# A change to a kernel

A Trainium2 kernel in Tile. Each change is traced through the code before it is run; then its result is given, and at the end why.

## The inputs

From the reference program:

~~~python
D_MODEL = 1024
BATCH = 1
SEQ = 2048
DEPTH = 1
CHUNK = 64
D_MIX = D_MODEL
EPS = 1e-6
NEG = -1e30
ATT_HEAD_DIM = 64
D_ATT = D_MIX // 4
ATT_HEADS = D_ATT // ATT_HEAD_DIM
ATT_LEFT_CHUNKS = 8
ATT_BAND = (ATT_LEFT_CHUNKS + 1) * CHUNK
MAX_REL = 128
N_REL = 2 * MAX_REL + 1
D_ML = D_MIX // 2
ML_HEADS = 4
ML_HEAD_DIM = D_ML // ML_HEADS
ML_CONV = 4
D_CONV = D_MIX - D_ATT - D_ML
CONV_WIDTH = 31
IN_SIZES = (D_ATT, D_ATT, D_ATT, D_ATT,
            D_ML, D_ML, D_ML, D_ML, D_ML,
            ML_HEADS, ML_HEADS,
            D_CONV, D_CONV, D_CONV)
D_IN = 4 * D_ATT + 5 * D_ML + 2 * ML_HEADS + 3 * D_CONV
kernel_name = "hybrid_chunk_attn_mlstm_conformer_conv"
_first_inputs = setup_inputs
_narrow_inputs = setup_inputs
~~~

The reference program's inputs, by name, type and shape:

~~~text
x: float32 [1, 2048, 1024]
norm_g: float32 [1, 1024]
w_in: float32 [1, 1024, 4360]
att_q_g: float32 [1, 64]
att_k_g: float32 [1, 64]
att_rel_bias: float32 [1, 4, 257]
ml_qk_conv_w: float32 [1, 4, 1024]
ml_qk_conv_b: float32 [1, 1024]
ml_b_i: float32 [1, 4]
ml_b_f: float32 [1, 4]
ml_out_g: float32 [1, 512]
cv_dw_w: float32 [1, 31, 256]
cv_dw_b: float32 [1, 256]
cv_ln_g: float32 [1, 256]
cv_ln_b: float32 [1, 256]
w_out: float32 [1, 1024, 1024]
~~~

## The kernel

This version passes the check below. Parts that the changes do not touch are left out, as marked.

~~~python
import collections
from contextlib import ExitStack
import concourse.bass as bass
import concourse.tile as tile
from concourse import mybir
from concourse.masks import make_identity
from concourse._compat import with_exitstack
F32 = mybir.dt.float32
F32R = mybir.dt.float32r
AF = mybir.ActivationFunctionType
ALU = mybir.AluOpType
AX = mybir.AxisListType
P = 128
S = 2048
D = 1024
TQ = 512
NQ = S // TQ
NB = TQ // P
KT = D // P
CS = 0.25 * 128.0 ** -0.5
# ... lines 21 to 31 stand in the diff
PLAN = ([("kv", TM, 8)] + [(f"c{a}{j}", CM, 2) for j in range(2) for a in "ba"]
# ... lines 33 to 42 stand in the diff
for _n, _k, _c in PLAN:
    PIECES[_n] = list(range(_at, _at + _c))
    _at += _c
NPIECE = _at
GATED = set(PIECES["qg"])
def order_of(q):
    return [f"out{i}" for i in range(8)] if q == NQ else (LATER if q else FIRST) + TAIL
LOG = None
@with_exitstack
def kernel_body(ctx: ExitStack, tc: tile.TileContext, x, xT, wp, wq, norm_g, qg, kg, bias, far,
                       mcw, mcb, gb, ml_g, cvw, cvb, ln_g, ln_b, out):
    nc = tc.nc
    PE, V, A, G = nc.tensor, nc.vector, nc.scalar, nc.gpsimd
    free = {"V": 0.0, "A": 0.0, "G": 0.0, "D": 0.0}
    wrote, read, grain = {}, {}, {}
    class Pool:
        def __init__(self, name, bufs, space=None):
            self.bufs, self.rings = bufs, {}
            self.pool = ctx.enter_context(tc.tile_pool(name=name, bufs=bufs, **({"space": space} if space else {})))
        def old(self, tag, bufs=None):
            ring = self.rings.get(tag, [])
            bufs = bufs or self.bufs
            return max([v for k, v in ends[ring[-bufs]].items()] + [0.0]) if len(ring) >= bufs else 0.0
        def tile(self, shape, dt, name, tag, bufs=None, cut=None, **k):
            t = self.pool.tile(shape, dt, name=name, tag=tag, **({"bufs": bufs} if bufs else {}), **k)
            n = t.tensor.name
            ends[n] = {"old": self.old(tag, bufs)}
            wrote[n, -1] = ends[n]["old"]
            if cut:
                grain[n] = cut
            self.rings.setdefault(tag, []).append(n)
            return t
    ends = collections.defaultdict(dict)
    const = Pool("const", 1)
    wpool = Pool("wpool", 2)
# ... lines 78 to 80 left out
    sl = Pool("sl", 2)
    sm = Pool("sm", 3)
    ps_mm = Pool("ps_mm", 2, bass.MemoryType.PSUM)
    ps_s = Pool("ps_s", 1, bass.MemoryType.PSUM)
    ps_t = Pool("ps_t", 2, bass.MemoryType.PSUM)
    ps_o = Pool("ps_o", 1, bass.MemoryType.PSUM)
    def ctile(shape, name, dt=F32):
# ... lines 88 to 102 stand in the diff
    mhalf = ctile([P, 16], "mhalf")
    G.memset(mhalf, -0.5)
    gx = ctile([P, KT], "gx")
# ... lines 106 to 120 left out
        dma(out=gqk, in_=qg.partition_broadcast(P))
        dma(out=kg_t, in_=kg.partition_broadcast(P))
        V.scalar_tensor_tensor(out=gqk, in0=gqk, scalar=0.125, in1=kg_t, op0=ALU.mult, op1=ALU.mult)
        dma(out=cvw_t, in_=cvw)
        V.tensor_scalar_mul(cvw_t, cvw_t, 0.5)
        dma(out=cvb_t, in_=cvb)
        dma(out=bias_t, in_=bias.rearrange("h p k -> p h k"))
        dma(out=far_t, in_=far.partition_broadcast(P))
        G.memset(bias_t[0:64, :, 192:256], NEG)
        dma(out=gb_t, in_=gb.partition_broadcast(P))
        dma(out=mcw_t, in_=mcw)
        dma(out=mcb_t, in_=mcb)
        dma(out=mlg, in_=ml_g)
        V.tensor_scalar_mul(mlg, mlg, 0.5)
        dma(out=lng, in_=ln_g)
        dma(out=lnb, in_=ln_b)
# ... lines 137 to 154 left out
    clk = {"t": 0.0, "tap": 0.0}
# ... lines 156 to 168 left out
    def busy(*aps):
        return max([max(read.get(k, 0.0), wrote.get(k, 0.0)) for ap in aps for k in keys(ap)]
                   + [wrote.get((ap.tensor.name, -1), 0.0) for ap in aps] + [0.0])
# ... lines 172 to 186 left out
    class Engine:
        def __init__(self, eng, key):
            self.eng, self.key = eng, key
        def __getattr__(self, name):
            fn = getattr(self.eng, name)
            def call(*a, **k):
                i = fn(*a, **k)
                aps = [v for v in a if isap(v)]
                out_ = [k["out"]] if "out" in k else aps[:1]
                aps = aps if "out" in k else aps[1:]
                acc = [k["accum_out"]] if isap(k.get("accum_out")) else []
# ... lines 198 to 217 left out
    V, A, G = Engine(V, "V"), Engine(A, "A"), Engine(G, "G")
    def dma(out, in_):
        start = max(clk["t"], rdy(in_), busy(out), free["D"])
        free["D"] = start + 4 * size(out) * out.shape[0] / 330e3
        was_read(in_, free["D"] + 1.0)
        was_written(out, free["D"] + 2.2)
        nc.sync.dma_start(out=out, in_=in_)
# ... lines 225 to 244 left out
    def spawn(gen, wait=0.0):
        c = {"g": gen, "r": clk["t"] + wait, "done": False}
        chains.append(c)
        return c
    def step(c):
        try:
            d = next(c["g"])
            c["r"] = clk["t"] + d if isinstance(d, (int, float)) else rdy(*d)
        except StopIteration:
            c["done"] = True
            chains.remove(c)
    def pace():
        while taps and free["V"] <= clk["t"] and clk["t"] - clk["tap"] >= TAP:
            clk["tap"] = clk["t"]
            fn, i = taps.pop(0)
            fn(i)
    def tick():
        for c in list(chains):
            if not c["done"] and c["r"] <= clk["t"]:
                step(c)
# ... lines 265 to 270 stand in the diff
                    if not c["done"]:
                        step(c)
                pace()
            else:
                t = min([c["r"] for c in chains] + ([until] if until is not None else []))
                if taps and free["V"] < t:
                    t = min(t, max(free["V"], clk["tap"] + TAP) + 0.01)
                stall(max(t, clk["t"] + 0.01), what)
                pace()
    def need(*aps, what=""):
        t = max([rdy(*aps)] + [wrote.get((ap.tensor.name, -1), 0.0) for ap in aps])
        if t > clk["t"]:
            wait_for(lambda: clk["t"] >= t, what or aps[0].tensor.name, t)
# ... lines 284 to 299 left out
    seq = [i for q, u in order for i in PIECES[u]]
    fresh = [i not in seq[:j] for j, i in enumerate(seq)]
    kept = {}
    ready = {}
    st = {"raw": 0, "next": 0, "used": 0, "at": 0, "lag": 0}
    raws = {}
    late = []
    box = {}
    def cols(i):
        return 528 if i in GATED else 512
    ring = []
    def ring_free():
        return len(ring) < WB or ring[-WB]()
    def new_w(i, j):
        flat = wpool.tile([P, 1056], F32R, name=f"w_{i}", tag="w", bufs=WB)
# ... lines 315 to 331 stand in the diff
    def feeder():
        while st["next"] < len(seq):
            j = st["next"]
            i = seq[j]
            raw_fetch()
            while late and rdy(late[0][1]) <= clk["t"]:
                keep(*late.pop(0))
            if not ring_free():
                yield 0.1
            elif not fresh[j]:
# ... lines 342 to 345 left out
                dma(out=f(w), in_=f(kept[i]))
                ready[j] = w
                st["next"] += 1
            elif j not in raws or rdy(raws[j]) > clk["t"] or free["A"] > clk["t"] + 1.0:
                yield 0.1
            else:
                w = new_w(i, j)
                raw = raws.pop(j)
# ... lines 354 to 359 stand in the diff
    def spent(n=1):
        for _ in range(n):
            ready.pop(st["used"])
            st["used"] += 1
    def next_unit(name):
        q, u = order[st["at"]]
        assert u == name, (u, name)
        st["at"] += 1
        return u
    def piece(j):
        wait_for(lambda: j in ready, "piece")
        need(ready[j])
# ... lines 372 to 378 stand in the diff
        ps = ps_mm.tile([P, 512], F32, name=f"pmm_{u}", tag="mm")
# ... lines 380 to 387 stand in the diff
        n = 264 if gated else 512
        step_ = 2 if gated else 1
        j0 = st["used"]
        ps = ps_new(u)
        c = slice(b * P, (b + 1) * P)
        i = 0
        for k in range(KT):
            w = piece((st["used"] if b == NB - 1 else j0 + k // step_))
            w = w[:, :, (k % step_) * n:(k % step_ + 1) * n] if gated else w
            need(xt[:, :, k, c])
            for s_, m_ in PASS:
                mm(ps[:, 0:n], xt[:, s_, k, c], w[:, m_, :], i == 0, i == 3 * KT - 1)
# ... lines 400 to 404 left out
    def cm(xt, u, ks=None):
        next_unit(u)
        ps = ps_new(u)
        i = 0
        for k in range(KT):
            w = piece(st["used"]).rearrange("p a (k c) -> p a k c", k=4)
            if ks is not None:
                wait_for(lambda: k in ks, f"{u} k{k}")
            need(xt[:, :, k, :])
            for s_, m_ in PASS:
                mm(ps, w[:, s_, k % 4, :], xt[:, m_, k, :], i == 0, i == 3 * KT - 1)
                i += 1
                tick()
            if k % 4 == 3:
                spent()
        return ps
    def split_to(mt, k, src):
        A.copy(out=mt[:, 0, k, :], in_=src)
        yield (mt[:, 0, k, :],)
        V.tensor_tensor(out=mt[:, 1, k, :], in0=src, in1=f(mt[:, 0, k, :]), op=ALU.subtract)
    done = set()
    def x_first(xt):
        rs = sm.tile([P, NB], F32, name="xrs", tag="xrs", bufs=2)
        ss = sm.tile([P, 2 * NB], F32, name="xss", tag="xss", bufs=1)
        xs = [io.tile([P, D], F32, name="xs", tag="io", padded_shape=[P, 1056]) for _ in range(2)]
        big = io.tile([P, 2, D], F32, name="xbig", tag="og", bufs=1, cut=D)
        xs += [big[:, i, :] for i in range(2)]
        for b in range(NB):
# ... lines 433 to 439 stand in the diff
            t = xs[b]
            yield (t,)
# ... lines 442 to 454 stand in the diff
            for hk in range(2):
                yield from bank_wait()
                pt, pt_ = bank("pxt")
# ... lines 458 to 473 stand in the diff
            yield max(0.0, busy(big) - clk["t"])
            for i in range(2):
                dma(out=big[:, i, :], in_=x[q * TQ + (b + i) * P:q * TQ + (b + i + 1) * P, :])
            for i in range(2):
                t = big[:, i, :]
                while rdy(t) > clk["t"] or ps_s.old("s") > clk["t"]:
                    yield max(0.05, max(rdy(t), ps_s.old("s")) - clk["t"])
                dump = ps_s.tile([P, D], F32, name="pdump", tag="s")
                A.activation(out=dump, in_=t, func=AF.Square, accum_out=ss[:, b + i:b + i + 1])
        yield (ss,)
# ... lines 484 to 490 stand in the diff
        yield from bank_wait()
# ... lines 492 to 506 stand in the diff
                t = xk[k - 2]
                yield (t, rb)
                yield max(0.0, busy(xt[:, 0, k - 2, :]) - clk["t"])
# ... lines 510 to 544 stand in the diff
    def do_kv(q, xt):
        next_unit("kv")
        cs = []
        for b in range(NB):
# ... lines 549 to 583 stand in the diff
        pend = []
        items = []
        qc = None
        att = [spawn(scores(q, items, pend)), spawn(attend(q, pend, ao))]
# ... lines 588 to 593 stand in the diff
        qb = q * NB + b
        n = min(qb + 1, 5)
        r0 = (qb + 1 - n) % 8
# ... lines 597 to 604 left out
        pss = ps_s.tile([P, 1024], F32, name="pss", tag="s")
        o_ = off
        for (c_, w_) in pieces:
# ... lines 608 to 614 stand in the diff
        if n == 5:
            V.memset(pss[64:128, off:off + 64], NEG)
        if lo:
            nf = sm.tile([P, 1], F32, name="nf", tag="nf")
            V.tensor_tensor_reduce(out=pr[:, 0:lo], in0=pss[:, off:off + lo],
# ... lines 620 to 622 left out
        V.tensor_tensor_reduce(out=pr[:, lo:nk], in0=pss[:, off + lo:off + nk],
                               in1=bias_t[:, h, 256 - nk + lo:256],
                               scale=-1.0, scalar=first, op0=ALU.add, op1=ALU.min, accum_out=nm)
        return pr, nm, n, qb
    def scores(q, items, pend):
        for i in range(4 * NB):
            while not items or len(pend) >= DEPTH:
# ... lines 630 to 639 stand in the diff
            spawn(soft(entry, pr[:, 0:n * P], nm, li))
    def soft(entry, pr, nm, li):
        yield (nm, pr)
        A.activation(out=pr, in_=pr, func=AF.Exp, scale=-1.0, bias=nm, accum_out=li)
        yield (li, pr)
        V.reciprocal(out=li, in_=li)
        V.tensor_scalar(out=pr, in0=pr, scalar1=li, scalar2=None, op0=ALU.mult)
        entry["ok"] = True
    def attend(q, pend, ao):
        pair = []
        for i in range(4 * NB):
            while not pend or not pend[0]["ok"]:
                yield 0.15
            e = pend[0]
            pr, n, qb, b_, h_ = e["pr"], e["n"], e["qb"], e["b"], e["h"]
# ... lines 655 to 661 stand in the diff
                yield from bank_wait()
                pt, pt_ = bank("ptp")
                for t in range(a0, a1):
                    tp(pt[:, t - a0, :], pr[:, t * P:(t + 1) * P])
                if eng is A:
                    A.copy(out=pT[:, a0:a1, :], in_=pt[:, 0:a1 - a0, :])
                else:
# ... lines 669 to 674 stand in the diff
                for t in range(n):
                    for hh in range(2):
# ... lines 677 to 682 stand in the diff
    def do_v(q, xt, vt):
        next_unit("v")
        for b in range(NB):
            ps = tm(xt, "v", b)
            A.copy(out=vt[:, :, b, 0:128], in_=ps.rearrange("p (h c) -> p h c", h=4))
            ps_done(ps)
    def gates(q, gt, FR, dd, cols, dec):
        fr = gt[:, 4:8, :].rearrange("p h b -> p (h b)")
# ... lines 691 to 696 stand in the diff
        yield (z,)
        V.tensor_scalar(out=z2, in0=z, scalar1=2.0, scalar2=None, op0=ALU.add)
        V.reciprocal(out=z2, in_=z2)
        V.tensor_tensor(out=z, in0=z, in1=z2, op=ALU.mult)
        V.tensor_tensor(out=z2, in0=z, in1=z, op=ALU.mult)
        V.tensor_scalar(out=pp, in0=z2, scalar1=1.0 / 17, scalar2=None, op0=ALU.mult)
        for j in (15, 13, 11, 9, 7, 5, 3):
            V.scalar_tensor_tensor(out=pp, in0=pp, scalar=1.0 / j, in1=z2, op0=ALU.add, op1=ALU.mult)
        V.scalar_tensor_tensor(out=pp, in0=pp, scalar=1.0, in1=z, op0=ALU.add, op1=ALU.mult)
        V.tensor_scalar(out=z, in0=fr, scalar1=0.0, scalar2=None, op0=ALU.min)
# ... lines 707 to 717 stand in the diff
        V.tensor_tensor_scan(out=rb, data0=rf, data1=zrow, initial=0.0, op0=ALU.add, op1=ALU.add)
        V.tensor_tensor(out=rc, in0=rc, in1=rb, op=ALU.subtract)
        V.tensor_tensor_scan(out=rcm, data0=rc, data1=rc, initial=NEG, op0=ALU.max, op1=ALU.max)
        yield (rcm, rb)
        yield from bank_wait()
        pt, pt_ = bank("ptr")
        tp(pt[0:1, 0, 0:NR], rcm[:, 127:128], NR)
        tp(pt[0:1, 0, NR:2 * NR], rb[:, 127:128], NR)
        row = sm.tile([1, 5, NR], F32, name="row", tag="row", bufs=1)
        V.tensor_copy(out=row[:, 0:2, :], in_=pt[0:1, 0, 0:2 * NR].rearrange("p (a b) -> p a b", a=2))
# ... lines 728 to 735 left out
        V.tensor_copy(out=m0.rearrange("p (h b) -> p h b", h=4), in_=mst[:, :, 0:NB])
        nx = row[:, 4, :]
        V.tensor_tensor(out=nx, in0=row[:, 0, :], in1=m0, op=ALU.max)
        V.tensor_scalar(out=nx, in0=nx, scalar1=-1.0, scalar2=None, op0=ALU.mult)
        dr = row[:, 2, :]
        V.tensor_tensor(out=dr, in0=m0, in1=nx, op=ALU.add)
        A.activation(out=dr, in_=dr, func=AF.Exp)
        yield (row,)
        dma(out=dd, in_=dr)
        dma(out=dec, in_=dd[0, :].partition_broadcast(P))
        yield from bank_wait()
        pt, pt_ = bank("ptc")
        tp(pt[0:NR, 0, 0:1], m0, 1)
        tp(pt[0:NR, 0, 1:2], nx, 1)
# ... lines 750 to 756 stand in the diff
        A.activation(out=rf, in_=rc, func=AF.Exp, bias=col[:, 1:2])
        yield (R2,)
        dma(out=FR, in_=R2)
        V.tensor_tensor(out=rb, in0=R2[:, 0, :], in1=rb, op=ALU.subtract)
        A.activation(out=rb, in_=rb, func=AF.Exp)
        yield (R,)
        yield from bank_wait()
        pt, pt_ = bank("ptw")
        for i, r in enumerate((rc, rf, rb)):
# ... lines 766 to 771 stand in the diff
    def do_o(q, xt):
        next_unit("o")
        og = io.tile([P, NB, 512], F32, name="og", tag="og", bufs=1, cut=P)
        for b in range(NB):
            ps = tm(xt, "o", b)
            A.activation(out=og[:, b, :], in_=ps, func=AF.Tanh, scale=0.5)
            ps_done(ps)
# ... lines 779 to 788 stand in the diff
        for j in range(3):
            V.scalar_tensor_tensor(out=acc, in0=raw[:, j:j + 512], scalar=mcw_t[:, i, j:j + 1], in1=acc,
                                   op0=ALU.mult, op1=ALU.add)
        G.tensor_copy(out=mch[:, i, :], in_=raw[:, 512:515])
        yield (acc,)
# ... lines 794 to 806 stand in the diff
        yield (dt, cols)
        for b in range(NB):
            V.scalar_tensor_tensor(out=dt[:, b, :], in0=dt[:, b, :], scalar=cols[:, 0, h, b:b + 1],
# ... lines 810 to 816 stand in the diff
        yield (k2,)
        yield from bank_wait()
        pk, pk_ = bank("pk")
        for b in range(NB):
            tp(pk[:, b, :], k2[:, b * P:(b + 1) * P])
        V.tensor_tensor(out=kw, in0=pk, in1=cols[:, 1, h, :].unsqueeze(2).to_broadcast([P, NB, P]),
                        op=ALU.mult)
        shut(pk_)
        while "q2" not in hb or "og" not in box:
            yield 0.5
        q2 = hb["q2"]
        og = box["og"]
        yield (q2, dt, iw)
        yield from bank_wait()
        pS, pS_ = bank("pS")
        for b in range(NB):
            c = slice(b * P, (b + 1) * P)
            mm(pS[:, b, :], k2[:, c], q2[:, c], True, True)
        V.scalar_tensor_tensor(out=dt, in0=pS, scalar=CS, in1=dt, op0=ALU.mult, op1=ALU.mult)
# ... lines 836 to 842 stand in the diff
            c = slice(b * P, (b + 1) * P)
            vv = vt[:, h, b, :]
            yield (dt, iw, kw, cst[h])
            while ps_o.old("o") > clk["t"] or rdy(dt, iw, kw, cst[h]) > clk["t"]:
                yield max(0.05, max(ps_o.old("o"), rdy(dt, iw, kw, cst[h])) - clk["t"])
            pp = ps_o.tile([P, 2, 256], F32, name="pp", tag="o")
            pu, ph = pp[:, 0, :], pp[:, 1, :]
            mm(pu[:, 0:129], kw[:, b, :], vv, True, True)
            mm(ph[:, 0:129], dt[:, b, :], vv, True, False)
            mm(ph[:, 0:129], iw[:, c], cst[h], False, True)
            V.scalar_tensor_tensor(out=cst[h], in0=cst[h], scalar=dec[:, h * NB + b:h * NB + b + 1],
                                   in1=pu[:, 0:129], op0=ALU.mult, op1=ALU.add)
            rd = sm.tile([P, 1], F32, name="rd", tag="rd")
            em = cols[:, 2, h, b:b + 1]
            V.tensor_scalar(out=rd, in0=ph[:, 128:129], scalar1=-1.0, scalar2=em, op0=ALU.mult, op1=ALU.max)
            V.scalar_tensor_tensor(out=rd, in0=ph[:, 128:129], scalar=em, in1=rd, op0=ALU.max, op1=ALU.max)
            V.reciprocal(out=rd, in_=rd)
            hm = og[:, b, hs]
# ... lines 861 to 867 stand in the diff
        yield (rs,)
        for b in range(NB):
            A.activation(out=og[:, b, hs], in_=og[:, b, hs], func=AF.Copy, scale=rs[:, b:b + 1])
        hb["want"] = True
        while ("z", h) not in box:
            yield 0.3
        yield (og[:, :, hs],)
        yield from bank_wait()
        pt, pt_ = bank("pto")
        for b in range(NB):
            tp(pt[:, b, :], og[:, b, hs])
        gz = box.pop(("z", h))
        V.scalar_tensor_tensor(out=gz, in0=pt.rearrange("p a b -> p (a b)"), scalar=mlg[:, h:h + 1], in1=gz,
                               op0=ALU.mult, op1=ALU.mult)
        shut(pt_)
# ... lines 883 to 904 stand in the diff
        ua = io.tile([P, 1056], F32, name="cvu", tag="io", cut=544)
        u = ua[:, 0:544]
        acc = ua[:, 544:1056]
# ... lines 908 to 913 stand in the diff
            A.activation(out=acc, in_=u[:, CW - 1:CW + 511], func=AF.Identity, scale=cvw_t[:, j, CW - 1:CW],
                         bias=cvb_t[:, j:j + 1])
            yield (acc,)
            taps.extend([(tap, i) for i in range(CW - 1)])
            box["taps", j] = True
        def tap(i):
            V.scalar_tensor_tensor(out=acc, in0=u[:, i:i + 512], scalar=cvw_t[:, j, i:i + 1], in1=acc,
                                   op0=ALU.mult, op1=ALU.add)
        spawn(first())
        return acc, u
    def ln_chain(convs, mt):
        while taps or not box.get(("taps", 1)) or not box.get(("taps", 0)):
            yield 0.5
        box.pop(("taps", 0))
# ... lines 928 to 931 left out
        for b in range(NB):
            yield from bank_wait()
# ... lines 934 to 942 left out
            rs = sm.tile([P, 1], F32, name="brs", tag="brs")
# ... lines 944 to 948 left out
        for j in range(2):
            while ("cz", j) not in box:
                yield 0.3
            yield (y[0], y[1])
            yield from bank_wait()
# ... lines 954 to 958 left out
            A.activation(out=t, in_=pt, func=AF.Tanh, scale=lng[:, j:j + 1], bias=lnb[:, j:j + 1])
            A.activation(out=u, in_=pt, func=AF.Identity, scale=lng[:, j:j + 1], bias=lnb[:, j:j + 1])
# ... lines 961 to 972 stand in the diff
        ps_done(ps)
        box[key] = t
    def att_gate(g, ps, ao):
# ... lines 976 to 1000 stand in the diff
    init_state()
    xks = None
    lnc = None
    for q in range(NQ):
        convs, heads, att, kdeps, gc = [], [], [], [], None
# ... lines 1006 to 1012 stand in the diff
                kdeps = do_kv(q, xt)
            elif u[:2] == "cb":
                if lnc:
                    wait_for(lambda: lnc["done"])
                convs.append(do_conv(q, xt, int(u[2]), xks))
            elif u == "qg":
                gt = sm.tile([P, 8, NB], F32, name="gt", tag="gt", bufs=1)
                ao = io.tile([P, 2, TQ], F32, name="ao", tag="ao", bufs=1)
                att = do_qg(q, xt, gt, ao, kdeps)
                cols_ = sm.tile([P, 3, 4, NB], F32, name="cols", tag="cols", bufs=2)
                dec = sm.tile([P, 4 * NB], F32, name="dec", tag="dec", bufs=2)
                FR = dram.tile([4 * NB, 2, P], F32, name="fr", tag="fr", bufs=2)
                dd = dram.tile([1, 4 * NB], F32, name="dd", tag="dd", bufs=2)
                gc = spawn(gates(q, gt, FR, dd, cols_, dec))
            elif u == "v":
                vt = io.tile([P, 4, NB, 129], F32, name="vt", tag="vt", bufs=1)
                G.memset(vt.rearrange("p h b c -> p (h b) c")[:, :, 128:129], 1.0)
                do_v(q, xt, vt)
            elif u == "o":
# ... lines 1032 to 1037 stand in the diff
                if h == 0:
                    box["mT"] = (xtile(f"mT_{q}"), q, set())
                heads.append(do_head(q, xt, h, vt, gc, cols_, dec, FR, heads[-1] if heads else None))
                if h == 3:
                    lnc = spawn(ln_chain(convs, box["mT"]))
            elif u[0] == "z":
                hb = heads[int(u[1])]
                wait_for(lambda: "want" in hb, u)
                step(spawn(gate(cm(xt, u), "gz", ("z", int(u[1])))))
            elif u[:2] == "cz":
                step(spawn(gate(cm(xt, u), "cz", (u[:2], int(u[2])))))
            elif u[:2] == "az":
# ... lines 1050 to 1062 stand in the diff
def _columns():
    import numpy as np
    o = np.cumsum([0, 256, 256, 256, 256, 512, 512, 512, 512, 512, 4, 4, 256, 256, 256])
    aq, ak, av, az, mq, mk, mv, mo, mz, mi, mf, ca, cb, cz = (int(v) for v in o[:14])
    r = np.arange
    c = {"kv": r(ak, ak + 512), "qg": np.concatenate([r(aq, aq + 256), r(mi, mi + 8)]), "v": r(mv, mv + 512),
         "o": r(mo, mo + 512)}
    for h in range(4):
        for n, b in (("mk", mk), ("mq", mq), ("z", mz)):
            c[f"{n}{h}"] = r(b + P * h, b + P * h + P)
    for j in range(2):
        for n, b in (("cb", cb), ("ca", ca), ("cz", cz), ("az", az)):
            c[f"{n}{j}"] = r(b + P * j, b + P * j + P)
    return c
def kernel(**inputs):
# ... lines 1078 to 1087 left out
    wp = np.zeros((NPIECE, P, 512), np.float32)
    for n, kind, _ in PLAN:
        w = w_out[:, :, P * int(n[3:]):P * int(n[3:]) + P] if n.startswith("out") else w_in[:, :, sel[n]]
        if n == "qg":
            wq = w.reshape(4, 2, P, 264).transpose(0, 2, 1, 3).reshape(4, P, 528)
# ... lines 1093 to 1118 left out
    for name, a in arrays.items():
        a = np.ascontiguousarray(a)
        feed[f"in_{name}"] = a
        args.append(nc.dram_tensor(f"in_{name}", a.shape, _mybir.dt.from_np(a.dtype),
                                   kind="ExternalInput").ap())
    args.append(nc.dram_tensor("out_0", (D, S), F32, kind="ExternalOutput").ap())
# ... lines 1125 to 1128 left out
~~~

## The check

Each version is built for the chip and then run in the instruction-level simulator with its race detector on. The run must end, and the outputs must be finite and agree with the reference within bounds. A version can fail by a data race, a semaphore race, a deadlock, NaN or inf, wrong values, a read of memory that it has not written, or a refusal by the build. The simulator fills memory that was never written with NaN and refuses most reads of bytes that still belong to an earlier tile. Tile gives a tile its slot at its first write; tiles of one tag take their slots in the order in which the code first writes them, while other ready work may be reordered; a deadlock over slots is found when the kernel is built.

## Change 1, to the kernel above

~~~diff
--- before.py
+++ after.py
@@ -21,11 +21,11 @@
 EPS = 1e-6
 NEG = -1e30
 CW = 31
-WB = 12
-LAG = 5
-XB, HB, AB, MB = 5, 4, 2, 1
-PTB, QSB, PRB = 2, 1, 3
+WB = 10
+LAG = 4
 DEPTH = 3
+SLOTS = {"X": (5, 512), "W": (4, 528), "H": (5, 512), "A": (2, 512), "M": (1, 516), "Q": (1, 768), "B": (2, 256), "R": (3, 640),
+         "T": (2, 640)}
 TAP = 1.2
 SEM = 0.12
 TM, CM = "tm", "cm"
@@ -33,10 +33,10 @@
         + [("qg", TM, 4), ("v", TM, 8), ("o", TM, 8)]
         + [(f"{n}{h}", CM, 2) for n in ("mk", "mq", "z") for h in range(4)]
         + [(f"{n}{j}", CM, 2) for n in ("az", "cz") for j in range(2)] + [(f"out{i}", CM, 2) for i in range(8)])
-FIRST = ["kv", "cb0", "ca0", "cb1", "ca1", "qg", "v", "o"]
-LATER = ["out0", "out1", "out2", "cb0", "ca0", "out3", "kv", "out4", "cb1", "ca1", "qg", "out5", "v", "out6", "o",
-         "out7"]
-TAIL = ["mk0", "mq0", "mk1", "mq1", "z0", "mk2", "mq2", "z1", "mk3", "mq3", "z2", "az0", "az1", "z3", "cz0", "cz1"]
+FIRST = ["kv", "cb0", "ca0", "cb1", "ca1", "qg", "v", "mk0", "mq0", "o", "mk1", "mq1"]
+LATER = ["out0", "out1", "out2", "cb0", "ca0", "out3", "kv", "out4", "cb1", "ca1", "qg", "out5", "v", "mk0", "mq0", "o",
+         "out6", "mk1", "mq1", "out7"]
+TAIL = ["z0", "mk2", "mq2", "z1", "mk3", "mq3", "az0", "az1", "z2", "cz0", "cz1", "z3"]
 KIND = {n: k for n, k, _ in PLAN}
 PIECES = {}
 _at = 0
@@ -88,15 +88,35 @@
         return const.tile(shape, dt, name=name, tag=name)
     def f(ap):
         return ap.bitcast(F32)
-    def slot(name, n, dt=F32, tag="H"):
-        return sl.tile([P, n], dt, name=name, tag=tag, bufs={"X": XB, "H": HB, "A": AB, "M": MB}[tag],
-                       padded_shape=[P, 516 if tag == "M" else 512])
+    in_use = {t: [] for t in SLOTS}
+    def can(tag):
+        u = in_use[tag]
+        return len(u) < SLOTS[tag][0] or u[-SLOTS[tag][0]] is None
+    def slot(name, n, dt=F32, tag="X"):
+        assert can(tag), (name, tag)
+        bufs, words = SLOTS[tag]
+        t = sl.tile([P, n], dt, name=name, tag=tag, bufs=bufs, padded_shape=[P, words])
+        in_use[tag].append(t.tensor.name)
+        return t
+    def drop(*aps):
+        for ap in aps:
+            for u in in_use.values():
+                if ap.tensor.name in u:
+                    u[u.index(ap.tensor.name)] = None
+    def take(name, n, dt=F32, tag="X"):
+        while not can(tag):
+            yield 0.1
+        return slot(name, n, dt, tag)
+    def grab(name, n, dt=F32, tag="X"):
+        wait_for(lambda: can(tag), f"slot {name}")
+        return slot(name, n, dt, tag)
     def xtile(name):
         return xpool.tile([P, 2, KT, TQ], F32R, name=name, tag="xT", cut=TQ)
     ident_0 = slot("ident_0", P)
     make_identity(nc, ident_0)
     ident_r = ctile([P, P], "ident_r", F32R)
     V.tensor_copy(out=ident_r, in_=ident_0)
+    drop(ident_0)
     ident = f(ident_r)
     ones = ctile([P, P], "ones")
     G.memset(ones, 1.0)
@@ -265,6 +285,7 @@
         pace()
     def wait_for(cond, what="", until=None):
         while not cond():
+            assert clk["t"] < 4000.0, what
             run = [c for c in chains if c["r"] <= clk["t"]]
             if run:
                 for c in run:
@@ -315,17 +336,15 @@
         ring.append(lambda: j < st["used"] and (not fresh[j] or i in kept))
         return flat[:, 0:2 * cols(i)].rearrange("p (a c) -> p a c", a=2)
     def raw_fetch():
-        while st["raw"] < min(len(seq), st["next"] + st["lag"]) and ring_free():
+        while st["raw"] < min(len(seq), st["next"] + st["lag"]):
             j = st["raw"]
             if fresh[j]:
-                flat = wpool.tile([P, 1056], F32, name=f"rw_{j}", tag="w", bufs=WB, cut=528)
-                ring.append(lambda: st["next"] > j + 1)
-                for a in range(2):
-                    i = seq[j + a]
-                    raw = flat[:, a * 528:a * 528 + cols(i)]
-                    dma(out=raw, in_=wq[i - PIECES["qg"][0]] if i in GATED else wp[i])
-                    raws[j + a] = raw
-            st["raw"] += 2
+                if not can("W"):
+                    return
+                i = seq[j]
+                raws[j] = slot(f"rw_{j}", cols(i), tag="W")
+                dma(out=raws[j], in_=wq[i - PIECES["qg"][0]] if i in GATED else wp[i])
+            st["raw"] += 1
     def keep(i, w):
         kept[i] = dram.tile([P, 2, cols(i)], F32R, name=f"wk_{i}", tag=f"wk_{i}")
         dma(out=f(kept[i]), in_=f(w))
@@ -354,6 +373,7 @@
                 (V.tensor_copy if j < 8 and j % 2 else A.copy)(out=w[:, 0], in_=raw)
                 (V if j < 8 and j % 2 == 0 else G).tensor_tensor(out=w[:, 1], in0=raw, in1=f(w[:, 0]),
                                                                  op=ALU.subtract)
+                drop(raw)
                 ready[j] = w
                 late.append((i, w))
                 st["next"] += 1
@@ -372,7 +392,7 @@
         return ready[j]
     held = []
     def ps_new(u):
-        wait_for(lambda: len(held) < 2, f"evac before {u}")
+        wait_for(lambda: len(held) < 2 or held[-2] is None, f"evac before {u}")
         t = ps_mm.old("mm")
         if t > clk["t"]:
             wait_for(lambda: clk["t"] >= t, f"evac before {u}", t)
@@ -380,8 +400,7 @@
         held.append(ps.tensor.name)
         return ps
     def ps_done(ps):
-        assert held[0] == ps.tensor.name
-        held.pop(0)
+        held[held.index(ps.tensor.name)] = None
     PASS = ((0, 0), (0, 1), (1, 0))
     def tm(xt, u, b):
         gated = u == "qg"
@@ -433,7 +452,7 @@
             dma(out=xs[b], in_=x[b * P:(b + 1) * P, :])
             if b == 0:
                 dma(out=gx, in_=norm_g)
-            st["lag"] = (4, 6, 8, 8)[b]
+            st["lag"] = (2, 3, 4, 4)[b]
             raw_fetch()
         st["lag"] = LAG
         for b in range(NB):
@@ -442,13 +461,15 @@
             dump = ps_s.tile([P, D], F32, name="pdump", tag="s")
             A.activation(out=dump[:, 0:512], in_=t[:, 0:512], func=AF.Square, scale=1.0 / 32,
                          accum_out=ss[:, 2 * b:2 * b + 1])
-            V.scalar_tensor_tensor(out=slot("xsq", 512), in0=t[:, 512:D], scalar=1.0 / D, in1=t[:, 512:D],
+            sq = yield from take("xsq", 512)
+            drop(sq)
+            V.scalar_tensor_tensor(out=sq, in0=t[:, 512:D], scalar=1.0 / D, in1=t[:, 512:D],
                                    op0=ALU.mult, op1=ALU.mult, accum_out=ss[:, 2 * b + 1:2 * b + 2])
             G.tensor_scalar(out=rs[:, b:b + 1], in0=ss[:, 2 * b:2 * b + 1], scalar1=ss[:, 2 * b + 1:2 * b + 2],
                             scalar2=EPS, op0=ALU.add, op1=ALU.add)
             G.tensor_tensor(out=rs[:, b:b + 1], in0=rs[:, b:b + 1], in1=mhalf[:, 0:1], op=ALU.pow)
             yield (rs,)
-            dg = slot("dg", 512, tag="X")[:, 0:P]
+            dg = yield from take("dg", P)
             A.activation(out=dg, in_=ident, func=AF.Copy, scale=rs[:, b:b + 1])
             yield (dg,)
             c = slice(b * P, (b + 1) * P)
@@ -458,16 +479,21 @@
                 for k in range(4):
                     mm(pt[:, k, :], t[:, (4 * hk + k) * P:(4 * hk + k + 1) * P], dg, True, True)
                 ks = slice(4 * hk, 4 * hk + 4)
-                xb = slot("xb", 512, tag="X").rearrange("p (a b) -> p a b", a=4)
+                xb = (yield from take("xb", 512)).rearrange("p (a b) -> p a b", a=4)
                 V.tensor_tensor(out=xb, in0=pt, in1=gx[:, ks].unsqueeze(2).to_broadcast([P, 4, P]), op=ALU.mult)
                 shut(pt_)
                 A.copy(out=xt[:, 0, ks, c], in_=xb)
                 V.tensor_tensor(out=xt[:, 1, ks, c], in0=xb, in1=f(xt[:, 0, ks, c]), op=ALU.subtract)
+                drop(xb)
+            drop(dg)
             done.add((0, b))
             if b == 1:
                 yield 0.1
                 load_consts()
-    def x_stat(q, rs):
+    def x_stat(q, rs, heads):
+        while not all(hb["c"]["done"] for hb in heads):
+            yield 0.3
+        box.pop("og", None)
         ss = sm.tile([P, NB], F32, name="xss4", tag="xss4", bufs=1)
         big = io.tile([P, 2, D], F32, name="xbig", tag="og", bufs=1, cut=D)
         for b in range(0, NB, 2):
@@ -484,7 +510,7 @@
         rsqrt(rs, ss, 1.0 / D, EPS, NB)
         done.add(("rs", q))
     def x_next(q, xt, rs, lnc, ks):
-        dg = slot("dg", 512, tag="A").rearrange("p (a b) -> p a b", a=4)
+        dg = (yield from take("dg", 512, tag="A")).rearrange("p (a b) -> p a b", a=4)
         for i in range(NB):
             A.activation(out=dg[:, i, :], in_=ident, func=AF.Copy, scale=rs[:, i:i + 1])
         yield (dg,)
@@ -492,15 +518,14 @@
         pr, pr_ = bank("prs")
         for b in range(NB):
             mm(pr[:, b, :], ones, dg[:, b, :], True, True)
-        rb = slot("rb", 512, tag="A")
+        rb = yield from take("rb", 512, tag="A")
         A.copy(out=rb, in_=pr.rearrange("p a b -> p (a b)"))
         shut(pr_)
+        drop(dg)
         xk = []
         for k in range(KT + 2):
             if k < KT:
-                while k > 2 and not lnc["done"]:
-                    yield 0.2
-                xk.append(slot("xk", 512, tag="X"))
+                xk.append((yield from take("xk", 512)))
                 yield max(0.0, busy(xk[-1]) - clk["t"])
                 dma(out=xk[-1], in_=xT[k * P:(k + 1) * P, q * TQ:(q + 1) * TQ])
             if k > 1:
@@ -510,35 +535,40 @@
                 V.scalar_tensor_tensor(out=t, in0=t, scalar=gx[:, k - 2:k - 1], in1=rb, op0=ALU.mult, op1=ALU.mult)
                 yield (t,)
                 yield from split_to(xt, k - 2, t)
+                drop(t)
                 ks.add(k - 2)
+        drop(rb)
     def norm_heads(raw, name):
-        sq = slot(name + "s", 256, tag="X")
+        sq = yield from take(name + "s", 256)
         A.activation(out=sq, in_=raw, func=AF.Square)
         yield (sq,)
         ss = sm.tile([P, 4], F32, name=name + "ss", tag="ass")
         V.tensor_reduce(out=ss, in_=sq.rearrange("p (h d) -> p h d", d=64), axis=AX.X, op=ALU.add)
+        drop(sq)
         rs = sm.tile([P, 4], F32, name=name + "rs", tag="ars")
         rsqrt(rs, ss, 1.0 / 64, EPS, 4)
         yield (rs,)
         n3 = raw.rearrange("p (h d) -> p h d", d=64)
         V.tensor_tensor(out=n3, in0=n3, in1=rs.unsqueeze(2).to_broadcast([P, 4, 64]), op=ALU.mult)
     def k_chain(q, b, ps):
-        raw = sl.tile([P, 256], F32, name="kr", tag="qkr")
+        raw = yield from take("kr", 256, tag="B")
         A.copy(out=raw, in_=ps[:, 0:256])
         A.copy(out=vR[:, (q * NB + b) % 8, :], in_=ps[:, 256:512])
         ps_done(ps)
         yield from norm_heads(raw, "k")
         n3 = raw.rearrange("p (h d) -> p h d", d=64)
         yield (raw,)
-        stk = slot("kstk", 512, F32R, "X").rearrange("p (a b) -> p a b", a=4)
+        stk = (yield from take("kstk", 512, F32R)).rearrange("p (a b) -> p a b", a=4)
         A.copy(out=stk[:, :, 0:64], in_=n3)
         yield (stk,)
         V.tensor_tensor(out=stk[:, :, 64:128], in0=n3, in1=f(stk[:, :, 0:64]), op=ALU.subtract)
+        drop(raw)
         yield (stk,)
         yield from bank_wait()
         pt, pt_ = bank("ptk", F32R)
         for h in range(4):
             tp(pt[:, h, :], stk[:, h, :])
+        drop(stk)
         pos = (q * NB + b) % 8
         A.copy(out=kT[:, :, pos * P:(pos + 1) * P], in_=pt)
         shut(pt_)
@@ -549,35 +579,39 @@
             if not q:
                 wait_for(lambda: (q, b) in done, f"x{b}")
             cs.append(spawn(k_chain(q, b, tm(xt, "kv", b))))
+            step(cs[-1])
             tick()
         return cs
     def q_chain(q, b, ps, gt, items, deps):
-        raw = sl.tile([P, 256], F32, name="qr", tag="qkr")
+        raw = yield from take("qr", 256, tag="B")
         A.copy(out=raw, in_=ps[:, 0:256])
         V.tensor_tensor(out=gt[:, :, b], in0=ps[:, 256:264], in1=gb_t, op=ALU.add)
         ps_done(ps)
+        box["gt"] = box.get("gt", 0) + 1
         yield from norm_heads(raw, "q")
         n3 = raw.rearrange("p (h d) -> p h d", d=64)
         V.tensor_tensor(out=n3, in0=n3, in1=gqk.unsqueeze(1).to_broadcast([P, 4, 64]), op=ALU.mult)
         yield (raw,)
-        stk = sl.tile([P, 4, 192], F32R, name="qstk", tag="qstk", bufs=QSB)
+        stk = (yield from take("qstk", 768, F32R, "Q")).rearrange("p (a b) -> p a b", a=4)
         A.copy(out=stk[:, :, 0:64], in_=n3)
         yield (stk,)
         V.tensor_tensor(out=stk[:, :, 64:128], in0=n3, in1=f(stk[:, :, 0:64]), op=ALU.subtract)
         V.tensor_copy(out=stk[:, :, 128:192], in_=f(stk[:, :, 0:64]))
+        drop(raw)
         yield (stk,)
         while not all(c["done"] for c in deps) or len(items) > 5:
             yield 0.3
         qT = []
         for v_ in range(2):
+            t = (yield from take(f"qT{v_}", 512, F32R)).rearrange("p (a b) -> p a b", a=4)
             yield from bank_wait()
-            t = slot(f"qT{v_}", 512, F32R, "X").rearrange("p (a b) -> p a b", a=4)
             pt, pt_ = bank("ptq", F32R)
             for h in range(4):
                 tp(pt[:, h, :], stk[:, h, 64 * v_:64 * v_ + P])
             A.copy(out=t, in_=pt)
             shut(pt_)
             qT.append(t)
+        drop(stk)
         items.extend([(b, h, qT) for h in range(4)])
     def do_qg(q, xt, gt, ao, kdeps):
         next_unit("qg")
@@ -588,6 +622,7 @@
         for b in range(NB):
             ps = tm(xt, "qg", b)
             qc = spawn(q_chain(q, b, ps, gt, items, list(kdeps) + ([qc] if qc else [])))
+            step(qc)
             tick()
         return att
     def att_s(q, b, h, qT):
@@ -608,7 +643,7 @@
             for v_ in range(2):
                 mm(pss[:, o_:o_ + w_], qT[v_][:, h, :], kT[:, h, c_:c_ + w_], v_ == 0, v_ == 1)
             o_ += w_
-        pr = sl.tile([P, 640], F32, name="pr", tag="pr", bufs=PRB)
+        pr = slot("pr", 640, tag="R")
         nm = sm.tile([P, 1], F32, name="nm", tag="nm")
         lo = max(0, nk - 256)
         first = -NEG
@@ -630,10 +665,12 @@
                 yield 0.2
             b, h, qT = items[0]
             yield (qT[0], qT[1])
-            while ps_s.old("s") > clk["t"]:
+            while ps_s.old("s") > clk["t"] or not can("R"):
                 yield max(0.05, ps_s.old("s") - clk["t"])
             items.pop(0)
             pr, nm, n, qb = att_s(q, b, h, qT)
+            if h == 3:
+                drop(*qT)
             li = sm.tile([P, 1], F32, name="li", tag="li", bufs=4)
             entry = {"pr": pr, "n": n, "qb": qb, "b": b, "h": h, "ok": False}
             pend.append(entry)
@@ -655,7 +692,7 @@
             if h_ == 0:
                 po_ = ps_o.tile([P, 2, P], F32, name="po", tag="po")
             yield (pr,)
-            pT = sl.tile([P, 5, P], F32, name="pT", tag="pT", bufs=PTB)
+            pT = (yield from take("pT", 640, tag="T")).rearrange("p (a b) -> p a b", a=5)
             for (a0, a1, eng) in ((0, min(n, 3), A), (3, n, V)):
                 if a1 <= a0:
                     continue
@@ -669,6 +706,7 @@
                     V.tensor_copy(out=pT[:, a0:a1, :], in_=pt[:, 0:a1 - a0, :])
                 shut(pt_)
             pend.pop(0)
+            drop(pr)
             pair.append(pT)
             if h_ % 2:
                 yield (pair[0], pair[1])
@@ -677,6 +715,7 @@
                         c = (h_ - 1 + hh) * 64
                         mm(po_[64 * hh:64 * hh + 64, h_ // 2, :], vR[:, (qb + 1 - n + t) % 8, c:c + 64],
                            pair[hh][:, t, :], t == 0, t == n - 1, share=0.5)
+                drop(*pair)
                 pair.clear()
             if h_ == 3:
                 A.copy(out=ao[:, :, b_ * P:(b_ + 1) * P], in_=po_)
@@ -691,6 +730,10 @@
         z = sm.tile([P, 16], F32, name="gz_", tag="gz_", bufs=1)
         z2 = sm.tile([P, 16], F32, name="gz2", tag="gz2", bufs=1)
         pp = sm.tile([P, 16], F32, name="gpp", tag="gpp", bufs=1)
+        while box.get("gt", 0) < NB:
+            yield 0.2
+        box["gt"] = 0
+        yield (gt,)
         V.tensor_scalar(out=z, in0=fr, scalar1=-1.0, scalar2=None, op0=ALU.mult)
         V.tensor_tensor(out=z, in0=z, in1=fr, op=ALU.min)
         A.activation(out=z, in_=z, func=AF.Exp)
@@ -707,11 +750,13 @@
         V.scalar_tensor_tensor(out=fr, in0=pp, scalar=-2.0, in1=z, op0=ALU.mult, op1=ALU.add)
         NR = 4 * NB
         yield (fr,)
+        R_ = yield from take("R", 512)
+        R2_ = yield from take("R2", 256)
         yield from bank_wait()
         pt, pt_ = bank("ptg")
         tp(pt[0:NR, 0, :], gt[:, 0:4, :].rearrange("p h b -> p (h b)"))
         tp(pt[0:NR, 1, :], fr)
-        R = sm.tile([NR, 4, P], F32, name="R", tag="R", bufs=1)
+        R = R_[0:NR, :].rearrange("p (a b) -> p a b", a=4)
         V.tensor_copy(out=R[:, 0:2, :], in_=pt[0:NR, 0:2, :])
         shut(pt_)
         rc, rf, rb, rcm = (R[:, i, :] for i in range(4))
@@ -750,7 +795,7 @@
         col = sm.tile([NR, 2], F32, name="col", tag="col", bufs=1)
         V.tensor_copy(out=col, in_=pt[0:NR, 0, 0:2])
         shut(pt_)
-        R2 = sm.tile([NR, 2, P], F32, name="R2", tag="R2", bufs=1)
+        R2 = R2_[0:NR, :].rearrange("p (a b) -> p a b", a=2)
         V.tensor_scalar(out=R2[:, 0, :], in0=rcm, scalar1=col[:, 0:1], scalar2=-1.0,
                         op0=ALU.max, op1=ALU.mult)
         A.activation(out=R2[:, 1, :], in_=R2[:, 0, :], func=AF.Exp, bias=col[:, 0:1])
@@ -766,6 +811,7 @@
             tp(pt[:, 0, i * NR:(i + 1) * NR], r, NR)
         V.tensor_copy(out=cols, in_=pt[:, 0, 0:3 * NR].rearrange("p (a h b) -> p a h b", a=3, h=4))
         shut(pt_)
+        drop(R_, R2_)
     def plus_one(t):
         yield (t,)
         V.tensor_scalar(out=t, in0=t, scalar1=1.0, scalar2=None, op0=ALU.add)
@@ -779,10 +825,10 @@
             spawn(plus_one(og[:, b, :]))
         return og
     def conv_silu(ps, i, hb, key):
-        raw = slot("mraw", 516, tag="M")
+        raw = yield from take("mraw", 516, tag="M")
         G.tensor_copy(out=raw[:, 0:3], in_=mch[:, i, :])
         A.copy(out=raw[:, 3:515], in_=ps)
-        acc = slot("macc", 512, tag="A")
+        acc = yield from take("macc", 512, tag="A")
         A.activation(out=acc, in_=ps, func=AF.Identity, scale=mcw_t[:, i, 3:4], bias=mcb_t[:, i:i + 1])
         ps_done(ps)
         yield (raw, acc)
@@ -794,13 +840,15 @@
         A.activation(out=raw[:, 0:512], in_=acc, func=AF.Tanh, scale=0.5)
         yield (raw,)
         V.scalar_tensor_tensor(out=acc, in0=raw[:, 0:512], scalar=1.0, in1=acc, op0=ALU.add, op1=ALU.mult)
+        drop(raw)
         hb[key] = acc
     def head_chain(q, h, hb, vt, gc, cols, dec, FR, before):
-        while not gc["done"] or before and "free" not in before:
-            yield 0.5
+        while not gc["done"] or before and "dt" not in before:
+            yield 0.3
         yield (FR,)
-        iw = slot("iw", TQ)
-        dt = slot("dt", TQ).rearrange("p (a b) -> p a b", a=4)
+        iw = yield from take("iw", TQ, tag="H")
+        dt = (yield from take("dt", TQ, tag="H")).rearrange("p (a b) -> p a b", a=4)
+        hb["dt"] = True
         yield max(0.0, busy(iw, dt) - clk["t"])
         for v_, t in ((0, dt), (1, iw.rearrange("p (a b) -> p a b", a=4))):
             dma(out=t, in_=FR[h * NB:(h + 1) * NB, v_, :].partition_broadcast(P))
@@ -810,7 +858,7 @@
                                    in1=mask, op0=ALU.add, op1=ALU.min)
         yield (dt,)
         A.activation(out=dt, in_=dt, func=AF.Exp)
-        kw = slot("kw", TQ).rearrange("p (a b) -> p a b", a=4)
+        kw = (yield from take("kw", TQ, tag="H")).rearrange("p (a b) -> p a b", a=4)
         while "k2" not in hb:
             yield 0.5
         k2 = hb["k2"]
@@ -836,7 +884,7 @@
         shut(pS_)
         V.scalar_tensor_tensor(out=iw, in0=q2, scalar=CS, in1=iw, op0=ALU.mult, op1=ALU.mult)
         ss = sm.tile([P, NB], F32, name="mss", tag="mss")
-        hb["taken"] = True
+        drop(k2, q2)
         mt = box["mT"]
         hs = slice(h * P, (h + 1) * P)
         for b in range(NB):
@@ -861,7 +909,7 @@
             V.scalar_tensor_tensor(out=hm, in0=ph[:, 0:128], scalar=rd, in1=hm, op0=ALU.mult, op1=ALU.mult)
             yield (hm,)
             A.activation(out=kw[:, b, :], in_=hm, func=AF.Square, accum_out=ss[:, b:b + 1])
-        hb["free"] = True
+        drop(iw, dt, kw)
         rs = sm.tile([P, NB], F32, name="mrs", tag="mrs")
         yield (ss,)
         rsqrt(rs, ss, 1.0 / P, 4.0 * EPS, NB)
@@ -883,22 +931,17 @@
         yield (gz,)
         k = h if h < 3 else 5
         yield from split_to(mt[0], k, gz)
+        drop(gz)
         mt[2].add(k)
     def do_head(q, xt, h, vt, gc, cols, dec, FR, before):
         hb = {}
         hb["c"] = spawn(head_chain(q, h, hb, vt, gc, cols, dec, FR, before))
-        ps = cm(xt, f"mk{h}")
-        if before:
-            wait_for(lambda: "taken" in before, "k slot")
-        a = spawn(conv_silu(ps, 4 + h, hb, "k2"))
-        step(a)
-        ps = cm(xt, f"mq{h}")
-        wait_for(lambda: a["done"], "q slot")
-        step(spawn(conv_silu(ps, h, hb, "q2")))
+        step(spawn(conv_silu(cm(xt, f"mk{h}"), 4 + h, hb, "k2")))
+        step(spawn(conv_silu(cm(xt, f"mq{h}"), h, hb, "q2")))
         return hb
     def do_conv(q, xt, j, ks=None):
         pb = cm(xt, f"cb{j}", ks)
-        t = slot("cvt", 512, tag="X")
+        t = grab("cvt", 512)
         A.activation(out=t, in_=pb, func=AF.Tanh, scale=0.5)
         ps_done(pb)
         pa = cm(xt, f"ca{j}")
@@ -908,6 +951,7 @@
         G.tensor_copy(out=u[:, 0:CW - 1], in_=cvh[:, j, :])
         V.scalar_tensor_tensor(out=u[:, CW - 1:CW + 511], in0=t, scalar=1.0, in1=pa, op0=ALU.add, op1=ALU.mult)
         ps_done(pa)
+        drop(t)
         def first():
             yield (u,)
             G.tensor_copy(out=cvh[:, j, :], in_=u[:, 512:512 + CW - 1])
@@ -961,12 +1005,14 @@
             shut(pt_)
             yield (t, u)
             V.scalar_tensor_tensor(out=t, in0=t, scalar=1.0, in1=u, op0=ALU.add, op1=ALU.mult)
-            V.scalar_tensor_tensor(out=t, in0=t, scalar=0.5, in1=box.pop(("cz", j)), op0=ALU.mult, op1=ALU.mult)
+            cz = box.pop(("cz", j))
+            V.scalar_tensor_tensor(out=t, in0=t, scalar=0.5, in1=cz, op0=ALU.mult, op1=ALU.mult)
+            drop(cz)
             yield (t,)
             yield from split_to(mt[0], 6 + j, t)
             mt[2].add(6 + j)
     def gate(ps, name, key):
-        t = slot(name, 512, tag="X")
+        t = yield from take(name, 512)
         A.activation(out=t, in_=ps, func=AF.Tanh, scale=0.5)
         yield (t,)
         V.scalar_tensor_tensor(out=t, in0=t, scalar=1.0, in1=ps, op0=ALU.add, op1=ALU.mult)
@@ -976,25 +1022,32 @@
         yield from gate(ps, "az", ("az", g))
         t = box.pop(("az", g))
         V.scalar_tensor_tensor(out=ao[:, g, :], in0=t, scalar=0.5, in1=ao[:, g, :], op0=ALU.mult, op1=ALU.mult)
+        drop(t)
         yield (ao,)
         mt = box["mT"]
         yield from split_to(mt[0], 3 + g, ao[:, g, :])
         mt[2].add(3 + g)
-    def finish(i, ps, xr, q):
+    def finish(i, ps, q):
+        while ("xr", q, i) not in box:
+            yield 0.1
+        xr = box.pop(("xr", q, i))
+        yield (xr,)
         V.tensor_tensor(out=xr, in0=ps, in1=xr, op=ALU.add)
         ps_done(ps)
         yield (xr,)
         dma(out=out[i * P:(i + 1) * P, q * TQ:(q + 1) * TQ], in_=xr)
+        drop(xr)
     def out_unit(i):
-        if i + 1 < KT:
-            fetch_x(i + 1)
+        fetch_x(i)
         ps = cm(box["mt"][0], f"out{i}", box["mt"][2])
-        step(spawn(finish(i, ps, box["xr"].pop(0), box["mt"][1])))
+        step(spawn(finish(i, ps, box["mt"][1])))
     def fetch_x(i):
-        q = box["mt"][1]
-        xr = slot("xr", 512)
+        spawn(fetching(i, box["mt"][1]))
+    def fetching(i, q):
+        xr = yield from take("xr", 512)
+        yield max(0.0, busy(xr) - clk["t"])
         dma(out=xr, in_=xT[i * P:(i + 1) * P, q * TQ:(q + 1) * TQ])
-        box.setdefault("xr", []).append(xr)
+        box["xr", q, i] = xr
     xt = xtile("xT_0")
     spawn(x_first(xt))
     spawn(feeder())
@@ -1006,7 +1059,7 @@
         for u in order_of(q):
             if u == "cb0" and q + 1 < NQ:
                 nrs = sm.tile([P, NB], F32, name="xrs", tag="xrs", bufs=2)
-                box["stat"] = spawn(x_stat(q + 1, nrs))
+                box["stat"] = spawn(x_stat(q + 1, nrs, box.get("heads", [])))
             if u.startswith("out"):
                 out_unit(int(u[3:]))
             elif u == "kv":
@@ -1032,6 +1085,7 @@
                 if "stat" in box:
                     st_ = box.pop("stat")
                     wait_for(lambda: st_["done"], "stat")
+                box.pop("og", None)
                 box["og"] = do_o(q, xt)
             elif u[:2] == "mk":
                 h = int(u[2])
@@ -1050,13 +1104,12 @@
                 if u == "az0":
                     wait_for(lambda: all(c["done"] for c in att), "attention")
                 step(spawn(att_gate(int(u[2]), cm(xt, u), ao)))
-        wait_for(lambda: all("free" in hb for hb in heads), "heads")
         box["mt"] = box["mT"]
+        box["heads"] = heads
         if q + 1 < NQ:
             xt = xtile(f"xT_{q + 1}")
             xks = set()
             spawn(x_next(q + 1, xt, nrs, lnc, xks))
-        fetch_x(0)
     for u in order_of(NQ):
         out_unit(int(u[3:]))
     wait_for(lambda: not chains, "end")
~~~

### Trace

1. The hunks in order.
- Constants: `WB` 12 to 10, `LAG` 5 to 4; `SLOTS` gives nine tags of pool `sl` their counts and widths.
- `FIRST`, `LATER`, `TAIL`: `mk0`, `mq0` move ahead of `o`; `az`, `cz` move ahead of `z2`, `z3`.
- `slot`, `can`, `drop`, `take`, `grab`: Python bookkeeping of ring use; default tag H becomes X.
- `wait_for`: assertion `clk["t"] < 4000.0`.
- `raw_fetch`, `feeder`: raw weights move from tag `w` to tag W, one piece per tile.
- `ps_new`, `ps_done`: `held` accepts out-of-order release of `mm` tiles.
- `x_first`, `x_stat`, `x_next`, `norm_heads`, `k_chain`, `q_chain`: take/drop; `x_stat` waits for earlier heads and pops `og`; the `lnc` wait goes.
- `do_kv`, `do_qg`: immediate `step`. `att_s`, `scores`, `attend`: tags R, T.
- `gates`: waits on `box["gt"]`; `R`, `R2` become views of X tiles.
- `conv_silu`, `head_chain`, `do_head`: tags M, A, H; waits "taken", "free", "k slot", "q slot" go.
- `do_conv`, `ln_chain`, `gate`, `att_gate`, `finish`, `fetching`: X tiles; `xr` passes through `box["xr", q, i]`.
- Main loop: pop of `og` before `do_o`; "heads" wait goes.

2. Space, per partition, 4 bytes a word. Old printed tags: `w` 12×4224 = 50688; X 10240, H 8192, A 4096, M 2064, `qkr` 2048, `qstk` 3072, `pr` 7680, `pT` 5120, `R` 2048, `R2` 1024; sum 96272. New: `w` 42240; X 10240, W 4×2112 = 8448, H 10240, A 4096, M 2064, Q 3072, B 2048, R 7680, T 5120; sum 95248. The total shrinks by 1024 bytes.

3. Ring rule. `can` demands that the tile `bufs` places back was dropped, and each printed `drop` follows the last emitted access of its tile, `drop(sq)` in `x_first` excepted. There no `yield` lies between the drop and the write, so nothing can take the slot first. The rule holds if first writes follow take order. Which tiles are taken without being written at once? Candidates are `R_`, `R2_`, `qT`, `kw`, `iw`, `dt`, `xk`, `xr`, `pT`.

4. `R_`, `R2_` in `gates`. `R_` is first written at `V.tensor_copy(out=R[:, 0:2, :], ...)` after one `bank_wait`. `R2_` is first written at `V.tensor_scalar(out=R2[:, 0, :], ...)`, several yields later. In between, X is taken by `q_chain` (`qs`, `qT0`, `qT1`). Say takes run R, R2, T1, T2, T3. T4 needs R dropped, and R drops only with R2 at the end of `gates`. So at most R, T1, T2, T3 precede R2 in write order, and R2 needs one of the five slots. The five entries before R in take order were dropped as T1..T3, R, R2 were admitted, so the accesses holding those slots were already emitted before R2's write. The count of live tiles stays at five. If the slot choice were a strict ring in write order, R2's slot would be that of the tile five writes back, which is the entry just before R; `can` at T3's take required that entry (five back from T3) dropped. That closes the case.

5. Can the bookkeeping itself jam while R is held? `gates` needs `box["gt"]` at 4, which all four `q_chain` raise after `ps_done(ps)`, and only then takes R. Taking `R_` then `R2_` needs entries five back dropped. Those may be `qT` tiles, dropped by `scores` at `h == 3`; `scores` and `attend` use R, T and banks, never X, and `items` is extended once both `qT` exist. One case: `qT0` of block b taken, R, R2 taken, then `qT1` needs the entry five back, older than `qT0`: a `qs` or an earlier block's `qT`. Those free without X. `gates` takes nothing further. Progress holds in this case.

6. Tag B, two slots. `k_chain` b=2 needs b=0's `raw` dropped, which needs X for `ks` and `kstk`. At q=0 `x_first` holds `dg` while taking `xb`: with `dg` held at entry e, takes up to e+4 pass. Could `xb` be the blocked e+5? Block b's takes after `dg`: `xb`, `xb`; `k_chain` of b-1 adds `ks`, `kstk`, and b-2 possibly `kstk`. Five takes could compete for four places. The `tm` for block b-1 runs 24 matmuls before its chain spawns, while `x_first` advances on ticks; the timing helpers are left out, so this jam stays possible and unproved.

7. `og` before heads. `mk0` now spawns `head_chain` before `o`. It waits on `"og" not in box`. A stale `og`? For q=1,2 the `x_stat` spawned at `cb0` pops it after the previous heads are done, and `o` waits on "stat". Head 0 of q needs `gc`, spawned at `qg`. For q=3 no `x_stat` is spawned (`q + 1 < NQ` false), and "stat" was popped at `o` of q=2. So `box["og"]` still holds q=2's tile while `mk0`, `mq0` of q=3 run, until `box.pop("og", None)` at unit `o`.

8. Does head 0 of q=3 reach `og = box["og"]` in that window? It needs `"q2" in hb`. `step(spawn(conv_silu(...mq0...)))` runs at most to `yield (raw, acc)`; `hb[key] = acc` comes after three more yields. `do_head` returns; the `h == 3` branch is skipped. Next unit `o`: `"stat" in box` is false, so `box.pop("og", None)` runs with no tick between, and `box["og"]` is reassigned only when `do_o` returns. The stale tile is never picked up. For q<3 the "stat" wait may step chains, but `x_stat` pops `og` only once earlier heads are done; `out0` at the start of `LATER` waits for `k` 0..7 in `mt[2]`, so those heads have finished by `cb0` (q=0 has none), and the pop occurs at its first step.

9. Tag A, two slots: `k2`, `q2` of head 0 are held until `drop(k2, q2)`, which needs `og`; `do_o` needs `mm` tiles, both released in `conv_silu` at `ps_done`. `mq0` needs M, dropped by `mk0`'s chain without outside help. `mk1` blocks on A holding M and its PSUM tile; head 0 frees it. `x_next` takes `dg`, `rb` after `z3`, when head 3 has dropped. `ps_new` tests `held[-2]`, which matches two buffers.

10. Tag H, five slots. Takes: iw0, dt0, then kw0 or iw1, dt1 ("dt" gate). Head 1 spawns after `o`; order iw0, dt0, iw1, dt1, kw0 still fits, kw1 waits on iw0. Head 2 spawns after `z0`, which needs head 0's "want", past its drop. Could iw2, dt2 starve kw1? Head 1 would hold entries 3,4; kw1, iw2, dt2 are entries 6,7,8, each needing 1,2,3: if kw1 came last it would wait on iw1. kw1 polls from before head 0's drop, and `cm(mk2)` follows `z0`, so it comes first provided `gc` and dt1 progressed.

11. Tail X holders. Among them are `gz` of `z2`, `cz0`, `cz1`, `z3`, then `xk`. `cz0` is dropped by `ln_chain`, which takes no printed X tile; its middle lines are left out. `xk` k takes wait for it through `can`, replacing the `lnc` wait. `xr` for `out0` competes with `xk`: `xk[k-2]` drops after `xk[k]` is taken; sequence xk0, xk1, xr, xk2 fits in five; `xr` i drops in `finish`, needing only `cm`. `out1`'s `ps_new` limits `xr` to about three. xk0, xk1, xr0, xr1, xr2, then xk2 would need xk0: early `x_next` steps make this timing-dependent.

12. Data. `gt` is read only after four writes; `R` views start at partition 0 with 512 and 256 words; W width 528 covers `cols`. `seq` freshness follows the new order.

13. Weighing. No certain fault appears. The possible ones are bookkeeping jams in X (steps 6, 11), which would trip the 4000 assertion at build. The riskiest new access is `og = box["og"]` at q=3, closed by `box.pop("og", None)` before `do_o`. A pass is expected, with a build-time jam as the main alternative.

Verdict before the run: it passes the check (chance of passing: 62 in 100).

### Result

The version passed the check.

## Why change 1 passed

A near version read memory that it had not written, or went out of bounds:

~~~text
RuntimeError: Attempt to read data for sbuf tensor gt_737 (id: 131) accessed memory that's partially uninitialized
~~~

From that version to this one:

~~~diff
--- before.py
+++ after.py
@@ -37,5 +37,5 @@
 LATER = ["out0", "out1", "out2", "cb0", "ca0", "out3", "kv", "out4", "cb1", "ca1", "qg", "out5", "v", "mk0", "mq0", "o",
          "out6", "mk1", "mq1", "out7"]
-TAIL = ["z0", "mk2", "mq2", "z1", "mk3", "mq3", "z2", "az0", "az1", "z3", "cz0", "cz1"]
+TAIL = ["z0", "mk2", "mq2", "z1", "mk3", "mq3", "az0", "az1", "z2", "cz0", "cz1", "z3"]
 KIND = {n: k for n, k, _ in PLAN}
 PIECES = {}
@@ -588,4 +588,5 @@
         V.tensor_tensor(out=gt[:, :, b], in0=ps[:, 256:264], in1=gb_t, op=ALU.add)
         ps_done(ps)
+        box["gt"] = box.get("gt", 0) + 1
         yield from norm_heads(raw, "q")
         n3 = raw.rearrange("p (h d) -> p h d", d=64)
@@ -730,4 +731,8 @@
         z2 = sm.tile([P, 16], F32, name="gz2", tag="gz2", bufs=1)
         pp = sm.tile([P, 16], F32, name="gpp", tag="gpp", bufs=1)
+        while box.get("gt", 0) < NB:
+            yield 0.2
+        box["gt"] = 0
+        yield (gt,)
         V.tensor_scalar(out=z, in0=fr, scalar1=-1.0, scalar2=None, op0=ALU.mult)
         V.tensor_tensor(out=z, in0=z, in1=fr, op=ALU.min)
~~~

The most fragile place is `gt`. `q_chain` now opens with `raw = yield from take("qr", 256, tag="B")`, and tag B has two slots, each held until `drop(raw)`. The `step(qc)` in `do_qg` can therefore return before `V.tensor_tensor(out=gt[:, :, b], ...)` is emitted. `gates` is spawned straight after `do_qg`, and its first instruction reads `fr`, which is `gt[:, 4:8, :]` for all four blocks.

The deciding rule comes from the code and the message: dependencies follow the order in which Python emits accesses, so a read emitted before its write is not ordered after it. In the earlier kernel `q_chain` had no yield before the `gt` write, and the `tick()` after each `spawn` emitted it at once.

This version counts the writes with `box["gt"] = box.get("gt", 0) + 1`, placed after the write, and `gates` holds at `while box.get("gt", 0) < NB`, then resets the count for the next quarter. The near version lacks those lines and stopped on `gt_737` as "partially uninitialized". It also has `TAIL` in another order, but that hunk changes no access to `gt`. That fits some blocks written and the last not yet. The message names no instruction; the reader is likely `V.tensor_scalar(out=z, in0=fr, ...)`. The pass is a simulator result; the chip was not run.

The trace in hindsight. Steps 5 and 12 carried the decisive fact, the wait on `box["gt"]`, but neither traced the blocking `take` on tag B that makes it necessary. Step 13 ranked `og` as riskiest instead; no run of this version without `box.pop("og", None)` is shown.

Step 8 is false in "three more yields": two follow `yield (raw, acc)`, namely `yield (acc,)` and `yield (raw,)`. Its conclusion stands. Step 11 names the wrong unit in "`out1`'s `ps_new`": at `out1`, `held[-2]` is the tile before `out0`'s, so it is `out2`'s `ps_new` that waits for `out0`'s release and limits `xr` to about three. The sums of step 2, 96272 and 95248, recount correctly.

Steps 6, 10 and 11 rested on timing helpers that are left out, step 11 also on unprinted `ln_chain` lines. The pass settles that the feared jams on X and H did not occur in this build.

To carry over. When a change puts a possible yield, such as a slot wait, ahead of a write in a Python-scheduled chain, list every other chain that reads that tile and check that an explicit condition keeps each read emitted after the writes of what it reads.
